# A change to a kernel

A Trainium2 kernel in raw Bass. Each change is traced through the code before it is run; then its result is given, and at the end why.

## The inputs

From the reference program:

~~~python
D_MODEL = 1024
BATCH = 1
SEQ = 512
DEPTH = 2
N_A_LAYERS = DEPTH // 2
N_B_LAYERS = DEPTH - N_A_LAYERS
EPS = 1e-5
N_MOD = 9
D_FF = 2816
FFN_HALF = 0.5
SSM_EXPAND = 2
D_INNER = SSM_EXPAND * D_MODEL
SSM_HEADDIM = 64
SSM_HEADS = D_INNER // SSM_HEADDIM
SSM_GROUPS = 8
SSM_STATE = 128
CONV_WIDTH = 4
CHUNK = 128
CONV_DIM = D_INNER + 2 * SSM_GROUPS * SSM_STATE
IN_PROJ_DIM = D_INNER + CONV_DIM + SSM_HEADS
ATT_HEADS = 16
KV_HEADS = 4
HEAD_DIM = 64
WINDOW = 128
kernel_name = "yoco_mamba2_swa_sink_macaron_adaln"
_drawn_inputs = setup_inputs
def setup_inputs(seed: int = 0) -> dict:
    key = jax.random.key(seed)
    ks = jax.random.split(key, 32)
    f32 = jnp.float32
    nrm = lambda k, shape, s: jax.random.normal(k, shape, f32) * s
    D = D_MODEL
    dt0 = jnp.exp(jax.random.uniform(ks[10], (N_A_LAYERS, SSM_HEADS), f32,
                                     np.log(1e-3), np.log(1e-1)))
    dt_bias = dt0 + jnp.log(-jnp.expm1(-dt0))
    return {
        "x": nrm(ks[0], (BATCH, SEQ, D), 1.0),
        "c": nrm(ks[1], (BATCH, D), 1.0),
        "ffn_norm_w": 1.0 + nrm(ks[2], (DEPTH, 2, D), 0.02),
        "ffn_w_gu": nrm(ks[3], (DEPTH, 2, D, 2 * D_FF), D ** -0.5),
        "ffn_w_down": nrm(ks[4], (DEPTH, 2, D_FF, D), D_FF ** -0.5),
        "mod_w": nrm(ks[5], (DEPTH, D, N_MOD * D), 0.5 * D ** -0.5),
        "mod_b": nrm(ks[6], (DEPTH, N_MOD * D), 0.02),
        "mix_norm_w": 1.0 + nrm(ks[7], (DEPTH, D), 0.02),
        "ssm_w_in": nrm(ks[8], (N_A_LAYERS, D, IN_PROJ_DIM), D ** -0.5),
        "ssm_conv_w": nrm(ks[9], (N_A_LAYERS, CONV_WIDTH, CONV_DIM), CONV_WIDTH ** -0.5),
        "ssm_conv_b": nrm(ks[11], (N_A_LAYERS, CONV_DIM), 0.02),
        "ssm_dt_bias": dt_bias,
        "ssm_a_log": jnp.log(jax.random.uniform(ks[12], (N_A_LAYERS, SSM_HEADS), f32, 1.0, 16.0)),
        "ssm_d": 1.0 + nrm(ks[13], (N_A_LAYERS, SSM_HEADS), 0.1),
        "ssm_norm_w": 1.0 + nrm(ks[14], (N_A_LAYERS, D_INNER), 0.02),
        "ssm_w_out": nrm(ks[15], (N_A_LAYERS, D_INNER, D), D_INNER ** -0.5),
        "kv_norm_w": 1.0 + nrm(ks[16], (D,), 0.02),
        "kv_mod_w": nrm(ks[17], (D, 2 * D), 0.5 * D ** -0.5),
        "kv_mod_b": nrm(ks[18], (2 * D,), 0.02),
        "w_kv": nrm(ks[19], (D, 2 * KV_HEADS * HEAD_DIM), D ** -0.5),
        "b_kv": nrm(ks[20], (2 * KV_HEADS * HEAD_DIM,), 0.02),
        "attn_w_q": nrm(ks[21], (N_B_LAYERS, D, ATT_HEADS * HEAD_DIM), D ** -0.5),
        "attn_b_q": nrm(ks[22], (N_B_LAYERS, ATT_HEADS * HEAD_DIM), 0.02),
        "attn_sinks": nrm(ks[23], (N_B_LAYERS, ATT_HEADS), 0.5),
        "attn_w_o": nrm(ks[24], (N_B_LAYERS, ATT_HEADS * HEAD_DIM, D), (ATT_HEADS * HEAD_DIM) ** -0.5),
        "attn_b_o": nrm(ks[25], (N_B_LAYERS, D), 0.02),
        "final_norm_w": 1.0 + nrm(ks[26], (D,), 0.02),
    }
def setup_inputs(seed=0):
    import zlib
    import numpy as np
    out = dict(_drawn_inputs(seed))
    spreads = {}
    factors = {'ffn_norm_w': 8.0,
     'mix_norm_w': 6.58,
     'ssm_conv_b': 21.217,
     'ssm_d': 200.0,
     'ssm_norm_w': 26.613,
     'kv_norm_w': 21.356,
     'kv_mod_b': 8.0,
     'b_kv': 64.0,
     'attn_b_q': 8.0,
     'attn_sinks': 200.0,
     'attn_b_o': 64.0,
     'final_norm_w': 23.397}
    for name, (base, spread) in spreads.items():
        noise = np.random.default_rng([zlib.crc32(name.encode()), seed]).standard_normal(out[name].shape)
        drawn = base * np.exp(spread * noise) if base else spread * noise
        out[name] = __import__('jax').numpy.asarray(drawn.astype(out[name].dtype))
    for name, factor in factors.items():
        out[name] = (out[name] * factor).astype(out[name].dtype)
    return out
~~~

## The kernel

This version passes the check below. Parts that the changes do not touch are left out, as marked.

~~~python
from contextlib import ExitStack
import concourse.bass as bass
from concourse import mybir
F32 = mybir.dt.float32
F32R = mybir.dt.float32r
ALU = mybir.AluOpType
ACT = mybir.ActivationFunctionType
AX = mybir.AxisListType
P = 128
D = 1024
T = 512
DT = D // P
FF = 2816
FT = FF // P
DIN = 2048
HEADS, GROUPS, HPG, HDIM = 32, 8, 4, 64
NCH = T // P
KV, QH = 4, 16
EPS = 1e-5
MASKED = -3.0e38
RING = 4
ONE = 1
SLAB = 8 * P
GU_SLABS = 2 * FT
DOWN_SPJ = 3
FFN_SLABS = GU_SLABS + DOWN_SPJ * DT
IN_SLABS = 6 * GROUPS
OUT_SLABS = 2 * DT
KV_SLABS = 4
Q_SLABS = DT
O_SLABS = DT
S_FFN0 = 0
S_IN = S_FFN0 + FFN_SLABS
S_OUT = S_IN + IN_SLABS
S_FFN1 = S_OUT + OUT_SLABS
S_KV = S_FFN1 + FFN_SLABS
S_FFN2 = S_KV + KV_SLABS
S_Q = S_FFN2 + FFN_SLABS
S_O = S_Q + Q_SLABS
S_FFN3 = S_O + O_SLABS
SLABS = S_FFN3 + FFN_SLABS
(M_SH1A, M_SC1A, M_G1A, M_SHMA, M_SCMA, M_GMA, M_SH2A, M_SC2A, M_G2A, M_KVSH, M_KVSC,
 M_SH1B, M_SC1B, M_G1B, M_SHMB, M_SCMB, M_GMB, M_SH2B, M_SC2B, M_G2B) = range(20)
NMOD = 20
MOD_FIRST = 2
MOD_GU = GU_SLABS // 8
MOD_DOWN = 4
MOD_FFN = MOD_GU + MOD_DOWN
COLS = {}
_at = 0
for _name, _n in (("c", DT), ("modb", NMOD * DT), ("nw_ffn0", DT), ("nw_ffn1", DT), ("nw_ffn2", DT), ("nw_ffn3", DT),
                  ("nw_mix0", DT), ("nw_mix1", DT), ("nw_kv", DT), ("nw_final", DT), ("b_o", DT), ("b_q", DT),
                  ("b_k", 2)):
    COLS[_name] = (_at, _at + _n)
    _at += _n
NCOLS = _at
SSM_CONV = GROUPS * 4 * 5
NSSM = SSM_CONV + 16 + 16
NROWS_S = 2 * HEADS
NROWS_A = KV * HDIM + QH
def trunk(nc, w_stream, w_mod, w_dt, x_in, cols_in, ssm_cols_in, ssm_rows_in, att_rows_in, out):
    ctx = ExitStack()
    with ctx:
        def sem(name):
            return ctx.enter_context(nc.semaphore(name))
        def sb(stack, name, shape, dt=F32):
            return stack.enter_context(nc.sbuf_tensor(name, shape, dt))
        x = sb(ctx, "x_trunk", [P, DT, T])
        h_hi = sb(ctx, "h_hi", [P, DT, T], F32R)
        h_lo = sb(ctx, "h_lo", [P, DT, T], F32R)
        raw = sb(ctx, "raw", [P, RING, SLAB])
        w_hi_sb = sb(ctx, "w_hi_sb", [P, RING, SLAB], F32R)
        w_lo_sb = sb(ctx, "w_lo_sb", [P, RING, SLAB], F32R)
        tmp = sb(ctx, "tmp", [P, 2, T])
        sumsq = sb(ctx, "sumsq", [P, T])
        rstd = sb(ctx, "rstd", [P, T])
        ones = sb(ctx, "ones", [P, P])
        eps = sb(ctx, "eps", [P, 1])
        spare = sb(ctx, "spare", [P, 17])
        cols = sb(ctx, "cols", [P, NCOLS])
        mod = sb(ctx, "mod", [P, NMOD, DT])
        c_act = sb(ctx, "c_act", [P, DT])
        scale_col = sb(ctx, "scale_col", [P, DT])
        gate_col = sb(ctx, "gate_col", [P, DT])
        def col(name):
            return cols[:, COLS[name][0]:COLS[name][1]]
        with ExitStack() as s:
            mod_raw = sb(s, "mod_raw", [P, 2, D])
            mod_acc = sb(s, "mod_acc", [P, D])
            a_hi = sb(s, "a_hi", [P, FT, T], F32R)
            a_lo = sb(s, "a_lo", [P, FT, T], F32R)
        with ExitStack() as s:
            sb(s, "gap0", [P, 3 * D])
            first_mod = sb(s, "first_mod", [P, 8 * MOD_FIRST, D])
            first_sq = sb(s, "first_sq", [P, DT, T])
        with ExitStack() as s:
            y_hi = sb(s, "y_hi", [P, 16, T], F32R)
            y_lo = sb(s, "y_lo", [P, 16, T], F32R)
            xs = sb(s, "xs", [P, 2, 2, T])
            bc = sb(s, "bc", [P, 2, 2, T])
            zs = sb(s, "zs", [P, 2, T])
            ssm_cols = sb(s, "ssm_cols", [P, NSSM])
            dt_tok = sb(s, "dt_tok", [P, NCH, HEADS])
            a_tok = sb(s, "a_tok", [P, NCH, HEADS])
            dd_tok = sb(s, "dd_tok", [P, NCH, HEADS])
            a_hi_tok = sb(s, "a_hi_tok", [P, NCH, HEADS], F32R)
            a_lo_tok = sb(s, "a_lo_tok", [P, NCH, HEADS], F32R)
            after_r = sb(s, "after_r", [P, P], F32R)
            ones_r = sb(s, "ones_r", [P, P], F32R)
            upto = sb(s, "upto", [P, P])
            ident = sb(s, "ident", [P, P])
            with ExitStack() as r:
                wdt = sb(r, "wdt", [P, DT, HEADS])
                wdt_hi = sb(r, "wdt_hi", [P, DT, HEADS], F32R)
                wdt_lo = sb(r, "wdt_lo", [P, DT, HEADS], F32R)
                ssm_rows = sb(r, "ssm_rows", [P, NROWS_S])
                soft = sb(r, "soft", [P, 5, NCH * HEADS])
                after = sb(r, "after", [P, P])
            ta_hi = sb(s, "ta_hi", [P, HPG, P], F32R)
            ta_lo = sb(s, "ta_lo", [P, HPG, P], F32R)
            el = sb(s, "el", [P, HPG, P])
            ee = sumsq[:, :].rearrange("p (h l) -> p h l", h=HPG)
            gm_t = sb(s, "gm_t", [P, P])
            b_tok = sb(s, "b_tok", [P, P])
            x_pad = sb(s, "x_pad", [P, 2, 2, P])
            x_dec = sb(s, "x_dec", [P, HPG, HDIM])
            state = sb(s, "state", [P, 2, 2, P])
            chunk_dec = sb(s, "chunk_dec", [P, HPG])
        with ExitStack() as s:
            k_all = sb(s, "k_all", [P, 2, T])
            v_all = sb(s, "v_all", [P, NCH, KV * HDIM])
            att_rows = sb(s, "att_rows", [P, NROWS_A])
            with ExitStack() as r:
                sb(r, "gap", [P, 2 * D])
                hkv_hi = sb(r, "hkv_hi", [P, DT, T], F32R)
                hkv_lo = sb(r, "hkv_lo", [P, DT, T], F32R)
            q_all = sb(s, "q_all", [P, DT, T])
            q_cur = sb(s, "q_cur", [P, 2, T])
            k_pad = sb(s, "k_pad", [P, 2, P + T])
            v_pad = sb(s, "v_pad", [P, NCH, 2, P])
            o_hi = sb(s, "o_hi", [P, DT, T], F32R)
            o_lo = sb(s, "o_lo", [P, DT, T], F32R)
            probs = sb(s, "probs", [P, 3, 4, 2 * P])
            probs_t = sb(s, "probs_t", [P, 2, 4, P])
            mask = sb(s, "mask", [P, 2, 2, 2 * P])
            ident_a = sb(s, "ident_a", [P, P])
            bq8 = sb(s, "bq8", [P, DT])
            gb_o = sb(s, "gb_o", [P, DT])
            stat4 = sb(s, "stat4", [P, 3, 6, 4])
        bank = [ctx.enter_context(nc.psum_tensor(f"bank{i}", [P, T], F32)) for i in range(8)]
        raw_loaded = [sem(f"raw_loaded{i}") for i in range(RING)]
        w_hi, w_lo, slab_used = sem("w_hi"), sem("w_lo"), sem("slab_used")
        in_loaded, x_loaded, ssm_loaded, att_loaded = sem("in_loaded"), sem("x_loaded"), sem("ssm_loaded"), sem("att_loaded")
        consts, c_ready = sem("consts"), sem("c_ready")
        mod_loaded = [sem("mod_loaded0"), sem("mod_loaded1")]
        first_loaded = [sem(f"first_loaded{i}") for i in range(8 * MOD_FIRST)]
        first_sq_ready = sem("first_sq_ready")
        mod_step, mod_mm, mod_col = sem("mod_step"), sem("mod_mm"), sem("mod_col")
        col_step = sem("col_step")
        ss_step, sq_ready, x_ready, stat_done, rs_step = (
            sem("ss_step"), sem("sq_ready"), sem("x_ready"), sem("stat_done"), sem("rs_step"))
        t_ready, h_hi_ready, h_lo_ready = sem("t_ready"), sem("h_hi_ready"), sem("h_lo_ready")
        silu_done, a_ready, a_hi_ready, a_lo_ready = (
            sem("silu_done"), sem("a_ready"), sem("a_hi_ready"), sem("a_lo_ready"))
        out_ready, out_stored = sem("out_ready"), sem("out_stored")
        block = ctx.enter_context(nc.Block())
        def load_slab(sp, n, slot):
            sp.wait_ge(w_lo, n - RING + 1)
            sp.dma_start(raw[:, slot, :], w_stream[n]).then_inc(raw_loaded[slot], 16)
        def prep_hi(act, b4, l, width=SLAB):
            s = l % RING
            act.wait_ge(raw_loaded[s], 16 * (b4 + l // RING) + 16)
            act.wait_ge(slab_used, 4 * b4 + l + 1)
            nc.scalar.activation(w_hi_sb[:, s, 0:width], raw[:, s, 0:width], ACT.Copy).then_inc(w_hi, 1)
        def prep_lo(dve, b4, l, width=SLAB):
            s = l % RING
            dve.wait_ge(w_hi, 4 * b4 + l + 1)
            nc.vector.tensor_tensor(w_lo_sb[:, s, 0:width], raw[:, s, 0:width], w_hi_sb[:, s, 0:width],
                                    ALU.subtract).then_inc(w_lo, 1)
        def product3(ps, s_hi, s_lo, m_hi, m_lo, start, stop):
            nc.tensor.matmul(ps, s_hi, m_hi, start=start, stop=False)
            nc.tensor.matmul(ps, s_hi, m_lo, start=False, stop=False)
            return nc.tensor.matmul(ps, s_lo, m_hi, start=False, stop=stop)
        def use_slab(pe, b4, l, ps, m_hi, m_lo, k0=0, tiles=8, ktiles=8, ready=None):
            s = l % RING
            pe.wait_ge(w_lo, 4 * b4 + l + 1)
            for k in range(tiles):
                if ready is not None:
                    ready(k0 + k)
                w = slice(k * P, (k + 1) * P)
                mm = product3(ps, w_hi_sb[:, s, w], w_lo_sb[:, s, w], m_hi[:, k0 + k, :], m_lo[:, k0 + k, :],
                              k0 + k == 0, k0 + k == ktiles - 1)
            mm.then_inc(slab_used, 1)
        def use_pair(pe, b4, l, banks, m_hi, m_lo, ready=None):
            for k in range(8):
# ... lines 196 to 206 left out
        def mod_block(dve, v, k, first=False):
# ... lines 208 to 213 left out
            if k == 0:
                if not first or v > 0:
                    dve.wait_ge(mod_mm, v)
                nc.vector.tensor_scalar(mod_acc[:, :], w, c_act[:, 0:1], None, ALU.mult).then_inc(mod_step, 1)
            else:
                dve.wait_ge(mod_step, 8 * v + k)
                nc.vector.scalar_tensor_tensor(mod_acc[:, :], w, c_act[:, k:k + 1], mod_acc[:, :],
                                               ALU.mult, ALU.add).then_inc(mod_step, 1)
        def mod_sum(pe, v, first=False):
            pe.wait_ge(mod_step, 8 * v + 8)
            if not first:
                pe.wait_ge(mod_col, v)
            for j in range(DT):
                mm = nc.tensor.matmul(bank[7][:, j:j + 1], mod_acc[:, j * P:(j + 1) * P], ones[:, 0:1],
                                      start=True, stop=True)
            mm.then_inc(mod_mm, 1)
        def mod_collect(dve, v):
            dve.wait_ge(mod_mm, v + 1)
            b = cols[:, COLS["modb"][0]:COLS["modb"][1]].rearrange("p (v j) -> p v j", j=DT)
            nc.vector.tensor_tensor(mod[:, v, :], bank[7][:, 0:DT], b[:, v, :], ALU.add).then_inc(mod_col, 1)
        def load_mod(sp, m, slot, first=False):
            if not first:
                sp.wait_ge(mod_step, m - 1)
            sp.dma_start(mod_raw[:, slot, :], w_mod[m]).then_inc(mod_loaded[slot], 16)
        def square(act, st, j):
            nc.scalar.activation(tmp[:, 0, :], x[:, j, :], ACT.Square).then_inc(sq_ready, 1)
        def clear_sum(dve):
            nc.vector.memset(sumsq[:, :], 0.0)
            nc.vector.memset(tmp[:, 0, :], 0.0).then_inc(ss_step, 1)
        def add_square(dve, st, j):
            dve.wait_ge(sq_ready, ONE + 8 * (st - 1) + j)
            dve.wait_ge(ss_step, 9 * (st - 1) + j + 1)
            nc.vector.tensor_tensor(sumsq[:, :], sumsq[:, :], tmp[:, 0, :], ALU.add).then_inc(ss_step, 1)
        def stat_tensor(pe, st):
            pe.wait_ge(ss_step, 9 * st)
            nc.tensor.matmul(bank[6][:, :], ones[:, :], sumsq[:, :], start=True, stop=False)
            pe.wait_ge(sq_ready, ONE + 8 * st)
            nc.tensor.matmul(bank[6][:, :], ones[:, :], tmp[:, 0, :], start=False, stop=True).then_inc(stat_done, 1)
        def rstd_scalar(act, st):
            nc.scalar.activation(spare[:, 10 + st:11 + st], eps[:, 0:1], ACT.Ln)
            act.wait_ge(stat_done, st + 1)
            nc.scalar.activation(rstd[:, :], bank[6][:, :], ACT.Ln, bias=eps[:, 0:1], scale=1.0 / D).then_inc(rs_step, 1)
            act.wait_ge(rs_step, 2 * st + 1)
            nc.scalar.activation(rstd[:, :], rstd[:, :], ACT.Exp, scale=-0.5).then_inc(rs_step, 1)
        def columns_vector(dve, count, sc, w):
            nc.vector.scalar_tensor_tensor(scale_col[:, :], mod[:, sc, :], 1.0, w, ALU.add, ALU.mult).then_inc(col_step, 1)
            dve.wait_ge(col_step, count)
        def norm_vector(dve, st, hs, sh, hi, lo):
            def rest(j):
                dve.wait_ge(h_hi_ready, 8 * hs + j + 1)
                nc.vector.scalar_tensor_tensor(lo[:, j, :], tmp[:, j % 2, :], mod[:, sh, j:j + 1], hi[:, j, :],
                                               ALU.add, ALU.subtract).then_inc(h_lo_ready, 1)
            dve.wait_ge(rs_step, 2 * st + 2)
            for j in range(DT):
                if 8 * hs + j > 1:
                    dve.wait_ge(h_lo_ready, 8 * hs + j - 1)
                nc.vector.scalar_tensor_tensor(tmp[:, j % 2, :], x[:, j, :], scale_col[:, j:j + 1], rstd[:, :],
                                               ALU.mult, ALU.mult).then_inc(t_ready, 1)
                if j:
                    rest(j - 1)
            rest(DT - 1)
        def norm_scalar(act, hs, sh, hi):
            for j in range(DT):
                act.wait_ge(t_ready, 8 * hs + j + 1)
                nc.scalar.activation(hi[:, j, :], tmp[:, j % 2, :], ACT.Identity, bias=mod[:, sh, j:j + 1],
                                     ).then_inc(h_hi_ready, 1)
        def project_turns(eng, body, last, turn):
            turns = DT // body
            if not last:
                with eng.Fori(0, turns) as i:
                    turn(i, False)
            else:
                with eng.Fori(0, turns - 1) as i:
                    turn(i, False)
                turn(turns - 1, True)
        def widths(l, spj):
            return 6 * P if spj == DOWN_SPJ and l % spj == spj - 1 else SLAB
        def project_tensor(pe, n0, ktiles, spj, body, m_hi, m_lo, ready, st, last=False, mod0=None):
            def turn(i, _):
                b4 = n0 // 4 + i * (body * spj // RING)
                for jj in range(body):
                    if spj == 1:
                        pe.wait_ge(x_ready, 8 * (st - 1) + body * i + jj - 1)
                    for s in range(spj):
                        if mod0 is not None and jj % 2 == 1 and s == spj - 1:
                            mod_sum(pe, mod0 + 2 * i + jj // 2)
                        use_slab(pe, b4, jj * spj + s, bank[4 + jj % 2][:, :], m_hi, m_lo, 8 * s,
                                 min(8, ktiles - 8 * s), ktiles, ready if jj == 0 else None)
            project_turns(pe, body, last, turn)
            stat_tensor(pe, st)
        def project_scalar(act, n0, spj, body, st, last=False):
            def turn(i, end):
                b4 = n0 // 4 + i * (body * spj // RING)
                for jj in range(body):
                    for s in range(spj):
                        l = jj * spj + s + 2
                        if not end or l < body * spj:
                            prep_hi(act, b4, l, widths(l, spj))
                    j = body * i + jj
                    act.wait_ge(x_ready, 8 * (st - 1) + j + 1)
                    square(act, st, j)
            project_turns(act, body, last, turn)
# ... lines 316 to 341 left out
        def ffn_turns(eng, mod0, turn):
            turns = FT // 2
            if mod0 is None:
                with eng.Fori(0, turns) as i:
                    turn(i, None, 0)
            else:
                with eng.Fori(0, MOD_GU) as v:
                    for part in range(2):
                        turn(2 * v + part, mod0 + v, part)
                turn(turns - 1, None, 0)
        def down_mod(mod0):
            return None if mod0 is None else mod0 + MOD_GU
        def ffn_tensor(pe, k, n0, hs, st, mod0=None, last=False):
            def turn(i, v, part):
                b4 = n0 // 4 + i
                for u in range(2):
                    use_pair(pe, b4, 2 * u, bank[2 * u:2 * u + 2], h_hi, h_lo,
                             (lambda j: pe.wait_ge(h_lo_ready, 8 * hs + j + 1)) if u == 0 else None)
                if part == 1:
                    mod_sum(pe, v)
            ffn_turns(pe, mod0, turn)
            project_tensor(pe, n0 + GU_SLABS, FT, DOWN_SPJ, 4, a_hi, a_lo,
                           lambda f: pe.wait_ge(a_lo_ready, ONE + FT * k + f + 1), st, last, down_mod(mod0))
        def ffn_scalar(act, k, n0, st, mod0=None, last=False):
            def turn(i, v, part):
                b4 = n0 // 4 + i
                for u in range(2):
                    f = 2 * i + u
                    prep_hi(act, b4, 2 * u + 2)
                    prep_hi(act, b4, 2 * u + 3)
                    act.wait_ge(slab_used, RING + 4 * b4 + 2 * u + 1)
                    act.wait_ge(a_ready, ONE + FT * k + f)
                    nc.scalar.activation(tmp[:, 0, :], bank[2 * u][:, :], ACT.Silu).then_inc(silu_done, 1)
                    act.wait_ge(a_ready, ONE + FT * k + f + 1)
                    nc.scalar.activation(a_hi[:, f, :], tmp[:, 1, :], ACT.Copy).then_inc(a_hi_ready, 1)
            ffn_turns(act, mod0, turn)
            project_scalar(act, n0 + GU_SLABS, DOWN_SPJ, 4, st, last)
        def ffn_vector(dve, k, n0, g, st, mod0, cols_before, last=False):
# ... lines 380 to 398 left out
            dve.wait_ge(mod_col, g + 1)
            nc.vector.tensor_scalar(gate_col[:, :], mod[:, g, :], 0.5, None, ALU.mult).then_inc(col_step, 1)
            dve.wait_ge(col_step, cols_before + 1)
            project_vector(dve, n0 + GU_SLABS, DOWN_SPJ, 4, lambda j: gate_col[:, bass.ds(j, 1)], st, last,
                           down_mod(mod0))
        wdt_split, dtp_done, soft_act, soft_dve, dec_done = (
# ... lines 405 to 416 left out
        cb = bank[4][:, 3 * P:4 * P]
        chunk = [slice(c * P, (c + 1) * P) for c in range(NCH)]
        def scan_a_tensor(pe, g, pp, c):
            if c == 0:
                pe.wait_ge(silu_x, 4 * g + 4)
            for i in range(2):
                nc.tensor.transpose(bank[4][:, i * P:(i + 1) * P], xs[:, pp, i, chunk[c]], ident[:, :])
            nc.tensor.transpose(bank[4][:, 2 * P:3 * P], bc[:, pp, 0, chunk[c]], ident[:, :])
            nc.tensor.matmul(cb, bc[:, pp, 0, chunk[c]], bc[:, pp, 1, chunk[c]], start=True, stop=True).then_inc(turned, 1)
            pe.wait_ge(ta_ready, 4 * g + c + 1)
            for n, (tri, ready) in enumerate(((after_r, seg_ready), (ones_r, sum_ready))):
                for part in (ta_hi, ta_lo):
                    mm = nc.tensor.matmul(bank[5 + n][:, :], tri[:, :], part[:, :, :].rearrange("p h l -> p (h l)"),
                                          start=(part is ta_hi), stop=(part is ta_lo))
                mm.then_inc(ready, 1)
        def scan_b_tensor(pe, g, c):
# ... lines 433 to 435 left out
            for pair in range(2):
                ps = bank[2 + pair][:, chunk[c]]
                for r in range(2):
                    mm = nc.tensor.matmul(ps, x_pad[:, r, pair, :], el[:, 2 * pair + r, :],
                                          start=(r == 0), stop=(c == 0 and r == 1))
                if c:
                    for r in range(2):
                        mm = nc.tensor.matmul(ps, state[:, r, pair, :], ee[:, 2 * pair + r, :],
                                              start=False, stop=(r == 1))
            mm.then_inc(y_done, 1)
            if c < NCH - 1:
                nc.tensor.matmul(bank[7][:, 0:HPG * HDIM], b_tok[:, :], x_dec[:, :, :].rearrange("p h d -> p (h d)"),
                                 start=True, stop=True).then_inc(st_done, 1)
        def ssm_tensor(pe):
# ... lines 450 to 453 left out
            for k in range(DT):
                mm = product3(bank[4][0:HEADS, :], wdt_hi[:, k, :], wdt_lo[:, k, :], h_hi[:, k, :], h_lo[:, k, :],
                              k == 0, k == DT - 1)
            mm.then_inc(dtp_done, 1)
            use_slab(pe, n4, 2, bank[2][:, :], h_hi, h_lo)
            pe.wait_ge(soft_act, 1)
            pe.wait_ge(ssm_consts, 6)
            for c in range(NCH):
                mm = nc.tensor.transpose(bank[5][:, c * HEADS:(c + 1) * HEADS], rstd[0:HEADS, chunk[c]],
                                         ident[0:HEADS, 0:HEADS])
            mm.then_inc(dtp_done, 1)
            use_slab(pe, n4, 3, bank[3][:, :], h_hi, h_lo)
            pe.wait_ge(soft_dve, SOFT_A + 1)
            nc.tensor.matmul(bank[5][:, 0:NCH * HEADS], after[:, :], a_tok[:, :, :].rearrange("p c h -> p (c h)"),
                             start=True, stop=True).then_inc(dec_done, 1)
            def group(i, pp, last=False):
                g = 2 * i + pp
                b4 = n4 + 1 + 3 * i
                def slab(s):
                    if s < 2:
                        pe.wait_ge(conv_step, 3 * (4 * g + 3 + s))
                    elif s < 4:
                        pe.wait_ge(z_read, 2 * g + s - 1)
                    else:
                        pe.wait_ge(conv_step, 3 * (4 * g + 1 + s))
                    use_slab(pe, b4, 6 * pp + s, bank[s % 2][:, :], h_hi, h_lo)
                slab(0)
                scan_a_tensor(pe, g, pp, 0)
                slab(1)
                for c in range(NCH):
                    if c and not last:
                        slab(c + 1)
# ... lines 486 to 489 left out
                    scan_b_tensor(pe, g, c)
                    if c < NCH - 1:
                        scan_a_tensor(pe, g, pp, c + 1)
                if not last:
                    slab(5)
                for t in range(2):
                    pe.wait_ge(gsq_ready, 2 * g + t + 1)
                    mm = nc.tensor.matmul(bank[7][:, :], ones[:, :], zs[:, t, :], start=(t == 0), stop=(t == 1))
                mm.then_inc(gstat_done, 1)
            with pe.Fori(0, GROUPS // 2 - 1) as i:
# ... lines 500 to 503 left out
            def turn(i, first):
                for part in range(1 if first else 0, 2):
                    for jj in range(2):
                        if part == 0:
                            pe.wait_ge(x_ready, 8 + 2 * i - 1 + jj)
                        use_slab(pe, S_OUT // 4 + i, 2 * part + jj, bank[jj][:, :], y_hi, y_lo, 8 * part, 8, 16,
                                 (lambda f: pe.wait_ge(y_lo_ready, ONE + f + 1)) if first else None)
# ... lines 511 to 514 left out
        SOFT_A = 17
        def conv_cols(g, t, tap):
            v = ssm_cols[:, 0:SSM_CONV].rearrange("p (g t k) -> p g t k", g=GROUPS, t=4)
            return v[:, g, t, tap:tap + 1]
        def conv_tile(pp, t):
            return xs[:, pp, t, :] if t < 2 else bc[:, pp, t - 2, :]
        def conv_scalar(act, g, pp, t, used, ps):
            act.wait_ge(slab_used, used)
            nc.scalar.activation(conv_tile(pp, t), ps, ACT.Identity, bias=conv_cols(g, t, 4),
                                 scale=conv_cols(g, t, 3)).then_inc(conv_init, 1)
        def conv_vector(dve, g, pp, t, ps):
            y = conv_tile(pp, t)
            dve.wait_ge(conv_init, 4 * g + t + 1)
            for back in range(1, 4):
                if back > 1:
                    dve.wait_ge(conv_step, 3 * (4 * g + t) + back - 1)
                nc.vector.scalar_tensor_tensor(y[:, back:], ps[:, 0:T - back], conv_cols(g, t, 3 - back),
                                               y[:, back:], ALU.mult, ALU.add).then_inc(conv_step, 1)
        def silu_tiles(act, g, pp, tiles):
            for t in tiles:
                act.wait_ge(conv_step, 3 * (4 * g + t + 1))
                nc.scalar.activation(conv_tile(pp, t), conv_tile(pp, t), ACT.Silu).then_inc(silu_x, 1)
        def ssm_scalar(act):
# ... lines 538 to 546 left out
            act.wait_ge(dtp_done, 1)
            nc.scalar.activation(rstd[0:HEADS, :], bank[4][0:HEADS, :], ACT.Copy).then_inc(soft_act, 1)
            act.wait_ge(soft_dve, 2)
            nc.scalar.activation(soft[:, 2, :], soft[:, 1, :], ACT.Exp).then_inc(soft_act, 1)
            nc.scalar.activation(ssm_rows[:, HEADS:2 * HEADS], ssm_rows[:, HEADS:2 * HEADS], ACT.Exp).then_inc(soft_act, 1)
            conv_scalar(act, 0, 0, 2, RING + S_IN + 3, bank[2][:, :])
            conv_scalar(act, 0, 0, 3, RING + S_IN + 4, bank[3][:, :])
            silu_tiles(act, 0, 0, range(4))
            act.wait_ge(dec_done, 1)
            nc.scalar.activation(a_hi_tok[:, :, :], a_tok[:, :, :], ACT.Copy)
            nc.scalar.activation(after_r[:, :], after[:, :], ACT.Copy)
            nc.scalar.activation(ones_r[:, :], ones[:, :], ACT.Copy)
            nc.scalar.activation(dd_tok[:, :, :].rearrange("p c h -> p (c h)"), bank[5][:, 0:NCH * HEADS],
                                 ACT.Exp).then_inc(soft_act, 1)
            def group(i, pp, last=False):
# ... lines 562 to 564 left out
                def z_copy(t):
                    act.wait_ge(slab_used, used + t + 1)
                    if t == 0:
                        act.wait_ge(gstat_done, ONE + g)
                    nc.scalar.activation(zs[:, t, :], bank[t][:, :], ACT.Copy).then_inc(z_read, 1)
                def scan(c):
                    act.wait_ge(seg_ready, 4 * g + c + 1)
                    nc.scalar.activation(el[:, :, :].rearrange("p h l -> p (h l)"), bank[5][:, :],
                                         ACT.Exp).then_inc(el_ready, 1)
                    act.wait_ge(sum_ready, 4 * g + c + 1)
                    nc.scalar.activation(sumsq[:, :], bank[6][:, :],
                                         ACT.Exp).then_inc(ee_ready, 1)
                for s in range(6):
# ... lines 578 to 599 left out
                act.wait_ge(gstat_done, ONE + g + 1)
                nc.scalar.activation(rstd[:, :], bank[7][:, :], ACT.Ln, bias=eps[:, 0:1],
                                     scale=1.0 / (2 * P)).then_inc(grs_step, 1)
                act.wait_ge(grs_step, 2 * g + 1)
# ... lines 604 to 612 left out
            def turn(i, first):
                b4 = S_OUT // 4 + i
                if not first:
                    prep_hi(act, b4, 2)
                    prep_hi(act, b4, 3)
                for jj in range(2):
                    prep_hi(act, b4, 4 + jj)
                    act.wait_ge(x_ready, 8 + 2 * i + jj + 1)
                    square(act, 2, 2 * i + jj)
# ... lines 622 to 624 left out
        def ssm_vector(dve):
# ... lines 626 to 628 left out
            def link(ins):
                step[0] += 1
                ins.then_inc(soft_dve, 1)
                dve.wait_ge(soft_dve, step[0])
# ... lines 633 to 640 left out
            v, na, e, sv, s2 = (soft[:, q, :] for q in range(5))
            dtv = dt_tok[:, :, :].rearrange("p c h -> p (c h)")
            bias = ssm_rows[:, 0:HEADS].unsqueeze(1).broadcast_to([P, NCH, HEADS])
            dve.wait_ge(dtp_done, 2)
            link(nc.vector.tensor_tensor(v.rearrange("p (c h) -> p c h", c=NCH),
                                         bank[5][:, 0:NCH * HEADS].rearrange("p (c h) -> p c h", c=NCH), bias, ALU.add))
            link(nc.vector.scalar_tensor_tensor(na, v, -1.0, v, ALU.mult, ALU.min))
            dve.wait_ge(soft_act, 2)
# ... lines 649 to 659 left out
            ea = ssm_rows[:, HEADS:2 * HEADS].unsqueeze(1).broadcast_to([P, NCH, HEADS])
            nc.vector.scalar_tensor_tensor(a_tok[:, :, :], dt_tok[:, :, :], -1.0, ea, ALU.mult, ALU.mult).then_inc(soft_dve, 1)
            dve.wait_ge(soft_dve, SOFT_A + 1)
            conv_vector(dve, 0, 0, 2, bank[2])
            conv_vector(dve, 0, 0, 3, bank[3])
            dve.wait_ge(soft_act, 4)
            nc.vector.tensor_tensor(a_lo_tok[:, :, :], a_tok[:, :, :], a_hi_tok[:, :, :], ALU.subtract).then_inc(soft_dve, 1)
            nc.vector.tensor_tensor(dd_tok[:, :, :], dd_tok[:, :, :], dt_tok[:, :, :], ALU.mult).then_inc(soft_dve, 1)
            nc.vector.memset(x_pad[:, :, :, :], 0.0).then_inc(soft_dve, 1)
            nc.vector.memset(state[:, :, :, :], 0.0).then_inc(soft_dve, 1)
            dve.wait_ge(soft_dve, SOFT_A + 5)
            dve.wait_ge(ssm_consts, 6)
            def by_head(tok, c, g):
                return tok[:, c, :].rearrange("p (g h) -> p g h", h=HPG)[:, g, :]
            def decays(g, c):
                u = upto[:, :].unsqueeze(1).broadcast_to([P, HPG, P])
                for ta, tok in ((ta_hi, a_hi_tok), (ta_lo, a_lo_tok)):
                    a = by_head(tok, c, g).unsqueeze(2).broadcast_to([P, HPG, P])
                    op = nc.vector.tensor_tensor(ta[:, :, :], u, a, ALU.mult)
                op.then_inc(ta_ready, 1)
            def group(i, pp, last=False):
                g = 2 * i + pp
                b4 = n4 + 1 + 3 * i
                def mix(c):
# ... lines 684 to 692 left out
                    nc.vector.tensor_copy(b_tok[:, :], bank[4][:, 2 * P:3 * P])
                    nc.vector.tensor_tensor(gm_t[:, :], cb, upto[:, :], ALU.mult).then_inc(g_ready, 1)
                    dve.wait_ge(g_ready, 4 * g + c + 1)
                    dve.wait_ge(el_ready, 4 * g + c + 1)
                    nc.vector.tensor_tensor(el[:, :, :], el[:, :, :], gm_t[:, :].unsqueeze(1).broadcast_to([P, HPG, P]),
                                            ALU.mult)
                    dve.wait_ge(ee_ready, 4 * g + c + 1)
                    nc.vector.tensor_copy(chunk_dec[:, :], ee[:, :, P - 1]).then_inc(cd_ready, 1)
                    dve.wait_ge(cd_ready, 4 * g + c + 1)
                    nc.vector.tensor_tensor(ee[:, :, :], ee[:, :, :],
# ... lines 703 to 718 left out
                for s in range(6):
# ... lines 720 to 729 left out
                    if s == 1:
                        prep_lo(dve, b4, 6 * pp + 2)
                        prep_lo(dve, b4, 6 * pp + 3)
                dve.wait_ge(y_done, 4 * g + NCH)
                dve.wait_ge(silu_z, 2 * g + 2)
                dve.wait_ge(y_lo_ready, ONE + 2 * g)
# ... lines 736 to 762 left out
            def turn(i, first):
                b4 = S_OUT // 4 + i
                if not first:
                    prep_lo(dve, b4, 2)
                    prep_lo(dve, b4, 3)
                for jj in range(2):
                    j = 2 * i + jj
                    prep_lo(dve, b4, 4 + jj)
                    add_square(dve, 2, j)
                    dve.wait_ge(slab_used, RING + 4 * b4 + 3 + jj)
                    nc.vector.scalar_tensor_tensor(x[:, j, :], bank[jj][:, :], mod[:, M_GMA, bass.ds(j, 1)], x[:, j, :],
                                                   ALU.mult, ALU.add).then_inc(x_ready, 1)
# ... lines 775 to 778 left out
        def kv_tensor(pe):
            n4 = S_KV // 4
            ready = lambda j: pe.wait_ge(h_lo_ready, 8 * 3 + j + 1)
            use_pair(pe, n4, 0, bank[0:2], hkv_hi, hkv_lo, ready)
            for l in range(2, 4):
                pe.wait_ge(w_lo, 4 * n4 + l + 1)
                for c in range(NCH):
                    for k in range(DT):
                        w = slice(k * P, (k + 1) * P)
                        mm = product3(bank[l][:, chunk[c]], hkv_hi[:, k, chunk[c]], hkv_lo[:, k, chunk[c]],
                                      w_hi_sb[:, l, w], w_lo_sb[:, l, w], k == 0, k == DT - 1)
                mm.then_inc(slab_used, 1)
        def kv_scalar(act):
            n4 = S_KV // 4
            prep_hi(act, n4, 2)
            prep_hi(act, n4, 3)
            norm_scalar(act, 4, M_SH1B, h_hi)
            for l in range(2):
                act.wait_ge(slab_used, RING + S_KV + l + 1)
                b = COLS["b_k"][0] + l
                nc.scalar.activation(k_all[:, l, :], bank[l][:, :], ACT.Identity, bias=cols[:, b:b + 1]).then_inc(k_ready, 1)
            prep_hi(act, n4, 4)
            prep_hi(act, n4, 5)
        def kv_vector(dve):
# ... lines 803 to 810 left out
            for l in range(2, 4):
                dve.wait_ge(slab_used, RING + S_KV + l + 1)
                o = slice((l - 2) * P, (l - 1) * P)
                nc.vector.tensor_tensor(v_all[:, :, o], bank[l][:, :].rearrange("p (c d) -> p c d", c=NCH),
                                        att_rows[:, o].unsqueeze(1).broadcast_to([P, NCH, P]), ALU.add).then_inc(v_ready, 1)
        att_consts, bq_ready, q_ready, gb_step = sem("att_consts"), sem("bq_ready"), sem("q_ready"), sem("gb_step")
        pad_ready, q_cur_ready, scored = sem("pad_ready"), sem("q_cur_ready"), sem("scored")
# ... lines 818 to 843 left out
            def turn(kt, n):
                half = n % 2
                pe.wait_ge(normed, 8 * kt + n + 1)
                for ab in range(2):
                    for b in range(2):
                        for part in range(2):
                            if half == 0 and b == 0 and part == 0:
                                continue
                            mm = nc.tensor.transpose(bank[4 + ab][:, (2 * b + part) * P:(2 * b + part + 1) * P],
                                                     probs[:, n % 3, 2 * ab + b, part * P:(part + 1) * P], ident_a[:, :])
                    mm.then_inc(probs_turned, 1)
# ... lines 855 to 889 left out
            def copy_q(kt, tt):
                if tt >= 2:
                    act.wait_ge(scored, ONE + 2 * (8 * kt + 2 * tt - 2))
                else:
                    act.wait_ge(scored, ONE + 16 * kt)
                nc.scalar.activation(q_cur[:, tt % 2, :], q_all[:, 4 * kt + tt, :], ACT.Copy).then_inc(q_cur_ready, 1)
            def exponentials(kt, n):
                u = 8 * kt + n
                st = stat4[:, n % 3, :, :]
                act.wait_ge(max_step, 4 * u + 4)
                for m in range(4):
                    nc.scalar.activation(probs[:, n % 3, m, :], probs[:, n % 3, m, :], ACT.Exp, bias=st[:, 1, m:m + 1],
                                         accum_out=st[:, 3, m:m + 1]).then_inc(exp_ready, 1)
                nc.scalar.activation(st[:, 2, :], st[:, 2, :], ACT.Exp).then_inc(sink_exp, 1)
            def turned(kt, n):
                lo = P if n % 2 == 0 else 0
                for ab in range(2):
                    act.wait_ge(probs_turned, 2 * (8 * kt + n) + ab + 1)
                    nc.scalar.activation(probs_t[:, ab, :, :].rearrange("p n q -> p (n q)")[:, lo:],
                                         bank[4 + ab][:, lo:], ACT.Copy).then_inc(pt_ready, 1)
            def output_hi(kt, tt):
                act.wait_ge(o_done, ONE + 8 * kt + 2 * tt + 2)
                nc.scalar.activation(o_hi[:, 4 * kt + tt, :], bank[6 + tt % 2][:, :], ACT.Copy).then_inc(o_hi_ready, 1)
# ... lines 913 to 927 left out
        def att_vector(dve):
            b = COLS["b_q"][0]
            nc.vector.tensor_scalar(bq8[:, :], cols[:, b:b + DT], HDIM ** -0.5, None, ALU.mult).then_inc(bq_ready, 1)
            nc.vector.tensor_tensor(gb_o[:, :], mod[:, M_GMB, :], col("b_o"), ALU.mult).then_inc(gb_step, 1)
            dve.wait_ge(gb_step, 1)
            with dve.Fori(0, 2) as i:
# ... lines 934 to 941 left out
            def pads(kt):
                for ab in range(2):
                    half = slice(ab * HDIM, (ab + 1) * HDIM)
                    nc.vector.tensor_copy(k_pad[half, ab, P:], k_all[half, kt, :]).then_inc(pad_ready, 1)
                dve.wait_ge(o_done, ONE + 8 * kt)
                v = v_all[:, :, :].rearrange("p c (k d) -> p c k d", k=2)
                for ab in range(2):
                    half = slice(ab * HDIM, (ab + 1) * HDIM)
                    op = nc.vector.tensor_copy(v_pad[:, :, ab, half], v[:, :, kt, half])
                op.then_inc(pad_ready, 1)
# ... lines 952 to 985 left out
            def output_lo(kt, tt):
                dve.wait_ge(o_hi_ready, 4 * kt + tt + 1)
                nc.vector.tensor_tensor(o_lo[:, 4 * kt + tt, :], bank[6 + tt % 2][:, :], o_hi[:, 4 * kt + tt, :],
                                        ALU.subtract).then_inc(o_lo_ready, 1)
# ... lines 990 to 1007 left out
        def _(sp):
            sp.dma_start(cols[:, :], cols_in).then_inc(in_loaded, 16)
            for m in range(8 * MOD_FIRST):
                sp.dma_start(first_mod[:, m, :], w_mod[m]).then_inc(first_loaded[m], 16)
# ... lines 1012 to 1020 left out
                def gu_turn(i, blocks):
                    for u in range(2):
                        for q in range(2):
                            if blocks:
                                load_mod(sp, 4 * i + (m0 + 2 * u + q), q)
                            load_slab(sp, 4 * i + (n0 + 2 * u + q), (n0 + 2 * u + q) % RING)
# ... lines 1027 to 1029 left out
                def down_turn(i, last):
                    for jj in range(4):
                        for q in range(3 if jj % 2 else 5):
                            k = 8 * (jj // 2) + 5 * (jj % 2) + q
                            if not last or k < 14:
                                load_mod(sp, 16 * i + (m0 + 8 * MOD_GU + k), k % 2)
                            if q < DOWN_SPJ:
                                l = n0 + GU_SLABS + DOWN_SPJ * jj + q
                                load_slab(sp, 4 * DOWN_SPJ * i + l, l % RING)
                for i in range(2):
                    down_turn(i, i == 1)
            def slabs(n0, n1):
                whole = (n1 - n0) // RING
                with sp.Fori(0, whole) as i:
                    for q in range(RING):
                        load_slab(sp, 4 * i + (n0 + q), (n0 + q) % RING)
                for n in range(n0 + whole * RING, n1):
                    load_slab(sp, n, n % RING)
            slabs_and_mods(6, 8 * mods0 + 2)
            sp.wait_ge(slab_used, RING + S_IN)
            sp.dma_start(ssm_cols[:, :], ssm_cols_in).then_inc(ssm_loaded, 16)
            sp.dma_start(wdt[:, :, :].rearrange("p k h -> p (k h)"), w_dt).then_inc(ssm_loaded, 16)
            sp.dma_start(ssm_rows[:, :], ssm_rows_in.partition_broadcast(P)).then_inc(ssm_loaded, 16)
# ... lines 1053 to 1056 left out
            slabs_and_mods(S_FFN1 + 6, 8 * mods1 + 2)
            sp.wait_ge(mod_mm, NMOD)
            sp.dma_start(att_rows[:, :], att_rows_in.partition_broadcast(P)).then_inc(att_loaded, 16)
            slabs(S_KV + 6, SLABS)
# ... lines 1061 to 1065 left out
        def _(pool):
            nc.gpsimd.memset(ones[:, :], 1.0).then_inc(slab_used, RING)
            nc.gpsimd.memset(eps[:, :], EPS).then_inc(consts, 1)
            for n, starts_at_one in enumerate((sq_ready, a_ready, a_lo_ready, y_lo_ready, gstat_done, q_ready, scored, masked,
                                               o_done, o_lo_ready)):
                nc.gpsimd.memset(spare[:, n:n + 1], 0.0).then_inc(starts_at_one, 1)
            pool.wait_ge(slab_used, RING + S_IN)
            pool.wait_ge(a_lo_ready, ONE + FT)
# ... lines 1074 to 1084 left out
            nc.gpsimd.memset(ident_a[:, :], 0.0).then_inc(att_consts, 1)
            nc.gpsimd.memset(k_pad[:, :, :], 0.0).then_inc(att_consts, 1)
            nc.gpsimd.memset(v_pad[:, :, :, :], 0.0).then_inc(att_consts, 1)
            pool.wait_ge(att_consts, 4)
            nc.gpsimd.affine_select(out=ident_a[:, :], in_=ident_a[:, :], compare_op=ALU.not_equal, fill=1.0, base=0,
# ... lines 1090 to 1099 left out
        def _(act):
            act.wait_ge(in_loaded, 16)
            nc.scalar.activation(c_act[:, :], col("c"), ACT.Silu).then_inc(c_ready, 1)
            act.wait_ge(x_loaded, 16)
            for j in range(DT):
# ... lines 1105 to 1182 left out
    def tiles(w):
        kt, nt = w.shape[0] // P, w.shape[1] // P
        return np.ascontiguousarray(w.reshape(kt, P, nt, P).transpose(2, 1, 0, 3)).reshape(nt, P, kt * P)
    def cut(w, per):
        n, _, width = w.shape
        full = np.zeros((n, P, per * SLAB), w.dtype)
        full[:, :, :width] = w
        return full.reshape(n, P, per, SLAB).transpose(0, 2, 1, 3).reshape(n * per, P, SLAB)
    def ffn(layer, half):
        gu = i["ffn_w_gu"][layer, half]
        pairs = np.stack([tiles(gu[:, :FF]), tiles(gu[:, FF:])], 1).reshape(GU_SLABS, P, SLAB)
        return [pairs, cut(tiles(i["ffn_w_down"][layer, half]), DOWN_SPJ)]
    def columns(v):
        return v.reshape(-1, P).T
    w_in = i["ssm_w_in"][0]
    z, xbc = tiles(w_in[:, :DIN]), tiles(w_in[:, DIN:DIN + DIN + 2 * GROUPS * P])
    def group_order(t, g):
        return [t[2 * g], t[2 * g + 1], t[16 + g], t[24 + g]]
# ... lines 1201 to 1215 left out
    cols = np.concatenate([columns(v) for v in (
        i["c"], mod_b, i["ffn_norm_w"][0, 0], i["ffn_norm_w"][0, 1], i["ffn_norm_w"][1, 0], i["ffn_norm_w"][1, 1],
        i["mix_norm_w"][0], i["mix_norm_w"][1], i["kv_norm_w"], i["final_norm_w"], i["attn_b_o"][0],
        i["attn_b_q"][0][feats], i["b_kv"][:KV * HDIM])], 1)
    taps = np.concatenate([i["ssm_conv_w"][0], i["ssm_conv_b"]], 0).reshape(5, 32, P)
    taps = np.stack([np.stack(group_order(taps.transpose(1, 2, 0), g)) for g in range(GROUPS)])
    ssm_cols = np.concatenate([taps.transpose(2, 0, 1, 3).reshape(P, SSM_CONV),
                               columns(np.repeat(i["ssm_d"][0], HDIM)), columns(i["ssm_norm_w"][0])], 1)
# ... lines 1224 to 1228 left out
def kernel(**inputs):
    import numpy as np
    import concourse.bacc as bacc
    from concourse.bass_utils import run_bass_kernel_spmd
    arrays = lay_out({k: np.asarray(v) for k, v in inputs.items()})
    nc = bacc.Bacc("TRN2", target_bir_lowering=False, num_devices=1)
    args = [nc.dram_tensor(n, a.shape, mybir.dt.from_np(a.dtype), kind="ExternalInput").ap() for n, a in arrays.items()]
    out = nc.dram_tensor("trunk_out", (P, DT, T), F32, kind="ExternalOutput").ap()
    trunk(nc, *args, out)
    r = run_bass_kernel_spmd(nc, [arrays], core_ids=[0])
    got = r.results[0]["trunk_out"]
    return got.transpose(2, 1, 0).reshape(1, T, D)
~~~

## The check

Each version is built for the chip and then run in the instruction-level simulator with its race detector on. The run must end, and the outputs must be finite and agree with the reference within bounds. A version can fail by a data race, a semaphore race, a deadlock, NaN or inf, wrong values, a read of memory that it has not written, or a refusal by the build. The simulator fills memory that was never written with NaN and refuses most reads of bytes that still belong to an earlier tile.

## Change 1, to the kernel above

~~~diff
--- before.py
+++ after.py
@@ -58,6 +58,8 @@
 NSSM = SSM_CONV + 16 + 16
 NROWS_S = 2 * HEADS
 NROWS_A = KV * HDIM + QH
+FIRST_LINE = 480
+STAGES = 25968
 def trunk(nc, w_stream, w_mod, w_dt, x_in, cols_in, ssm_cols_in, ssm_rows_in, att_rows_in, out):
     ctx = ExitStack()
     with ctx:
@@ -65,6 +67,14 @@
             return ctx.enter_context(nc.semaphore(name))
         def sb(stack, name, shape, dt=F32):
             return stack.enter_context(nc.sbuf_tensor(name, shape, dt))
+        eps = sb(ctx, "eps", [P, 1])
+        spare = sb(ctx, "spare", [P, 17])
+        cols = sb(ctx, "cols", [P, NCOLS])
+        mod = sb(ctx, "mod", [P, NMOD, DT])
+        c_act = sb(ctx, "c_act", [P, DT])
+        scale_col = sb(ctx, "scale_col", [P, DT])
+        gate_col = sb(ctx, "gate_col", [P, DT])
+        sb(ctx, "to_line", [P, FIRST_LINE - (8 + 24 + NCOLS + 6 + NMOD * DT + 3 * DT)])
         x = sb(ctx, "x_trunk", [P, DT, T])
         h_hi = sb(ctx, "h_hi", [P, DT, T], F32R)
         h_lo = sb(ctx, "h_lo", [P, DT, T], F32R)
@@ -74,14 +84,6 @@
         tmp = sb(ctx, "tmp", [P, 2, T])
         sumsq = sb(ctx, "sumsq", [P, T])
         rstd = sb(ctx, "rstd", [P, T])
-        ones = sb(ctx, "ones", [P, P])
-        eps = sb(ctx, "eps", [P, 1])
-        spare = sb(ctx, "spare", [P, 17])
-        cols = sb(ctx, "cols", [P, NCOLS])
-        mod = sb(ctx, "mod", [P, NMOD, DT])
-        c_act = sb(ctx, "c_act", [P, DT])
-        scale_col = sb(ctx, "scale_col", [P, DT])
-        gate_col = sb(ctx, "gate_col", [P, DT])
         def col(name):
             return cols[:, COLS[name][0]:COLS[name][1]]
         with ExitStack() as s:
@@ -99,16 +101,6 @@
             xs = sb(s, "xs", [P, 2, 2, T])
             bc = sb(s, "bc", [P, 2, 2, T])
             zs = sb(s, "zs", [P, 2, T])
-            ssm_cols = sb(s, "ssm_cols", [P, NSSM])
-            dt_tok = sb(s, "dt_tok", [P, NCH, HEADS])
-            a_tok = sb(s, "a_tok", [P, NCH, HEADS])
-            dd_tok = sb(s, "dd_tok", [P, NCH, HEADS])
-            a_hi_tok = sb(s, "a_hi_tok", [P, NCH, HEADS], F32R)
-            a_lo_tok = sb(s, "a_lo_tok", [P, NCH, HEADS], F32R)
-            after_r = sb(s, "after_r", [P, P], F32R)
-            ones_r = sb(s, "ones_r", [P, P], F32R)
-            upto = sb(s, "upto", [P, P])
-            ident = sb(s, "ident", [P, P])
             with ExitStack() as r:
                 wdt = sb(r, "wdt", [P, DT, HEADS])
                 wdt_hi = sb(r, "wdt_hi", [P, DT, HEADS], F32R)
@@ -119,34 +111,47 @@
             ta_hi = sb(s, "ta_hi", [P, HPG, P], F32R)
             ta_lo = sb(s, "ta_lo", [P, HPG, P], F32R)
             el = sb(s, "el", [P, HPG, P])
-            ee = sumsq[:, :].rearrange("p (h l) -> p h l", h=HPG)
+            x_pad = sb(s, "x_pad", [P, 2, 2, P])
+            state = sb(s, "state", [P, 2, 2, P])
             gm_t = sb(s, "gm_t", [P, P])
             b_tok = sb(s, "b_tok", [P, P])
-            x_pad = sb(s, "x_pad", [P, 2, 2, P])
             x_dec = sb(s, "x_dec", [P, HPG, HDIM])
-            state = sb(s, "state", [P, 2, 2, P])
+            after_r = sb(s, "after_r", [P, P], F32R)
+            ones_r = sb(s, "ones_r", [P, P], F32R)
+            upto = sb(s, "upto", [P, P])
+            ident = sb(s, "ident", [P, P])
+            dt_tok = sb(s, "dt_tok", [P, NCH, HEADS])
+            a_tok = sb(s, "a_tok", [P, NCH, HEADS])
+            dd_tok = sb(s, "dd_tok", [P, NCH, HEADS])
+            a_hi_tok = sb(s, "a_hi_tok", [P, NCH, HEADS], F32R)
+            a_lo_tok = sb(s, "a_lo_tok", [P, NCH, HEADS], F32R)
+            ssm_cols = sb(s, "ssm_cols", [P, NSSM])
             chunk_dec = sb(s, "chunk_dec", [P, HPG])
+            ee = sumsq[:, :].rearrange("p (h l) -> p h l", h=HPG)
         with ExitStack() as s:
             k_all = sb(s, "k_all", [P, 2, T])
             v_all = sb(s, "v_all", [P, NCH, KV * HDIM])
             att_rows = sb(s, "att_rows", [P, NROWS_A])
+            sb(s, "to_line_a", [P, D - NROWS_A])
             with ExitStack() as r:
-                sb(r, "gap", [P, 2 * D])
+                sb(r, "gap", [P, D])
                 hkv_hi = sb(r, "hkv_hi", [P, DT, T], F32R)
                 hkv_lo = sb(r, "hkv_lo", [P, DT, T], F32R)
             q_all = sb(s, "q_all", [P, DT, T])
             q_cur = sb(s, "q_cur", [P, 2, T])
-            k_pad = sb(s, "k_pad", [P, 2, P + T])
-            v_pad = sb(s, "v_pad", [P, NCH, 2, P])
             o_hi = sb(s, "o_hi", [P, DT, T], F32R)
             o_lo = sb(s, "o_lo", [P, DT, T], F32R)
             probs = sb(s, "probs", [P, 3, 4, 2 * P])
             probs_t = sb(s, "probs_t", [P, 2, 4, P])
             mask = sb(s, "mask", [P, 2, 2, 2 * P])
+            k_pad = sb(s, "k_pad", [P, 2, P + T])
+            v_pad = sb(s, "v_pad", [P, NCH, 2, P])
             ident_a = sb(s, "ident_a", [P, P])
             bq8 = sb(s, "bq8", [P, DT])
             gb_o = sb(s, "gb_o", [P, DT])
             stat4 = sb(s, "stat4", [P, 3, 6, 4])
+        sb(ctx, "stages", [P, STAGES])
+        ones = sb(ctx, "ones", [P, P])
         bank = [ctx.enter_context(nc.psum_tensor(f"bank{i}", [P, T], F32)) for i in range(8)]
         raw_loaded = [sem(f"raw_loaded{i}") for i in range(RING)]
         w_hi, w_lo, slab_used = sem("w_hi"), sem("w_lo"), sem("slab_used")
~~~

### Trace

1. Hunks in order.
- Two constants are added, FIRST_LINE = 480 and STAGES = 25968.
- `eps` through `gate_col` move ahead of `x`, followed by a filler `to_line`.
- The old small-buffer block, with `ones`, is removed there.
- In the SSM stage, the constants move from before the scoped `wdt`..`after` group to after `state`; `x_pad` and `state` move directly behind `el`; the `ee` alias line moves.
- In the attention stage, filler `to_line_a` is added, `gap` shrinks to D, and `k_pad`/`v_pad` move behind `mask`.
- A reservation `stages` and then `ones` come last.
- No instruction, semaphore, bank or shape of a used buffer changes.

2. Resident space, in floats per partition. NCOLS is 8+160+32+16+8+8+8+8+2 = 250, so its 32-byte padding is 6. The filler is 480 - (8+24+250+6+160+24) = 8, a positive width. `x` to `rstd` is 6×4096 + 1024 + 512 + 512 = 26624. The stage base is 27104; before it was 26624 + 128 + 472 = 27224. Every stage buffer shifts with the base.

3. Is `ones` inside some stage's range? Stage sizes:
- FFN 2048+1024+11264+11264 = 25600.
- First 3072+16384+4096 = 23552.
- SSM ends with `chunk_dec` at 25928 (padded).
- Attention ends at 24024.

All are below 25968, so `ones`, at 27104+25968 = 53072, overlaps none. It is still written by `nc.gpsimd.memset(ones[:, :], 1.0)`, and `stages` is never accessed.

4. Does the total fit? 53200 floats are 212800 bytes. The Trainium skill's SBUF page gives about 208 KiB usable after the DMA scratch, which is 212992 bytes. The former peak was 27224+25928 = 53152 floats, 212608 bytes. The growth is 192 bytes and under 200 bytes remain. Any small allocation by the builder would eat into that; no printed line shows one. This is thin but fits as summed.

5. SSM overlays, offsets from the stage base. The scoped group starts at 21504: `wdt` 21504, `wdt_hi` 21760, `wdt_lo` 22016, `ssm_rows` 22272, `soft` 22336, `after` 22976–23104. Then `ta_hi` 21504, `ta_lo` 22016, `el` 22528–23040, `x_pad` 23040–23552, `state` 23552. Formerly `gm_t` lay over the tail of `after`; now `x_pad` does.

6. Can the memset of `x_pad` hit `after` while it is still read? Its printed readers are the PE matmul with `after[:, :]`, which increments `dec_done`, and ACT's `activation(after_r[:, :], after[:, :], ACT.Copy)`, issued after `act.wait_ge(dec_done, 1)`. The printed `soft_act` increments are the `rstd` copy (1), two Exps (2, 3) and the `dd_tok` Exp (4). The Exp stands behind the `after_r` copy on ACT, whose queue the skill's PSUM page calls strict FIFO. DVE issues the memset only after `dve.wait_ge(soft_act, 4)`, so both reads precede it. That ordering is also what the `a_lo_tok` subtract relies on for `a_hi_tok`, which has no increment of its own.

7. Is a long-lived SSM constant overwritten by scratch? `gm_t` 24064, `b_tok` 24192, `x_dec` 24320, `after_r` 24576, `ones_r` 24704, `upto` 24832, `ident` 24960, `dt_tok` 25088 up to `ssm_cols` 25728–25920, `chunk_dec` 25920. They are disjoint from one another and from the scoped group, which ends at 23104.

8. FFN0 to SSM: `a_lo` spans 14336–25600, so `upto` and `ident` now lie over f = 20. The pool first waits `slab_used` RING + S_IN and `a_lo_ready` ONE + FT, covering all 22 tiles. The SSM loads wait on the same `slab_used`, which means every down slab was consumed. `y_hi` and `y_lo` keep offsets 0 and 8192, so the `mod_raw` overlap is unchanged.

9. Attention: `k_all` 0, `v_all` 1024, `att_rows` 2048–2320, filler to 3072. `hkv_hi` is 4096–8192 and `hkv_lo` 8192–12288, both inside `a_hi`, clear of the K/V data. FFN2 writes `a_hi` from 3072, above what must survive. The `att_rows` load waits `mod_mm` NMOD, so `mod_acc` is finished.

10. `q_all` 3072, `q_cur` 7168, `o_hi` 8192, `o_lo` 12288, `probs` 16384, `probs_t` 19456, `mask` 20480, `k_pad` 21504–22784, `v_pad` 22784–23808, `ident_a` 23808. Do early pool memsets strike live `a_lo`? `k_pad` and `v_pad` now cover f = 14 to 18; formerly they lay in `a_hi`. `ident_a` was at 23056, `a_lo` f = 17, and its memset precedes both. The pool's waits there are left out. One that drains all of FFN2 would cover either place; the printed lines show no partial wait.

11. FFN3 over attention buffers: on PE, FFN3's gate/up slabs follow the O-projection, so `o_hi`, `o_lo` and the pads are read first. `bq8` and `gb_o`, at 23936 and 23944, are written in `att_vector`, after FFN2's down results are consumed by DVE.

12. Weighing: the riskiest new access is the `x_pad` memset over `after`, closed by `dve.wait_ge(soft_act, 4)`. The narrow space total and the unseen pool waits remain as smaller risks. No printed line leads to a failure; the forecast is a pass.

Verdict before the run: it passes the check (chance of passing: 88 in 100).

### Result

The version passed the check. It also gave the right result on a Trainium2 chip.

## Why change 1 passed

A near version read memory that it had not written, or went out of bounds:

~~~text
RuntimeError: Attempt to read data for sbuf tensor ones (id: 27) accessed memory that's potentially conflicting with
  - a_lo_tok (line 68, 
~~~

From that version to this one:

~~~diff
--- before.py
+++ after.py
@@ -60,4 +60,5 @@
 NROWS_A = KV * HDIM + QH
 FIRST_LINE = 480
+STAGES = 25968
 def trunk(nc, w_stream, w_mod, w_dt, x_in, cols_in, ssm_cols_in, ssm_rows_in, att_rows_in, out):
     ctx = ExitStack()
@@ -74,5 +75,5 @@
         scale_col = sb(ctx, "scale_col", [P, DT])
         gate_col = sb(ctx, "gate_col", [P, DT])
-        sb(ctx, "to_line", [P, FIRST_LINE - (1 + 17 + NCOLS + NMOD * DT + 3 * DT)])
+        sb(ctx, "to_line", [P, FIRST_LINE - (8 + 24 + NCOLS + 6 + NMOD * DT + 3 * DT)])
         x = sb(ctx, "x_trunk", [P, DT, T])
         h_hi = sb(ctx, "h_hi", [P, DT, T], F32R)
@@ -91,5 +92,4 @@
             a_hi = sb(s, "a_hi", [P, FT, T], F32R)
             a_lo = sb(s, "a_lo", [P, FT, T], F32R)
-            ones = sb(s, "ones", [P, P])
         with ExitStack() as s:
             sb(s, "gap0", [P, 3 * D])
@@ -151,4 +151,6 @@
             gb_o = sb(s, "gb_o", [P, DT])
             stat4 = sb(s, "stat4", [P, 3, 6, 4])
+        sb(ctx, "stages", [P, STAGES])
+        ones = sb(ctx, "ones", [P, P])
         bank = [ctx.enter_context(nc.psum_tensor(f"bank{i}", [P, T], F32)) for i in range(8)]
         raw_loaded = [sem(f"raw_loaded{i}") for i in range(RING)]
~~~

The weak point is `ones`. The pool writes it once, in `nc.gpsimd.memset(ones[:, :], 1.0)`, yet `stat_tensor` and the group sum in `ssm_tensor` read it in later stages.

The stages overlay one another from one base, so `ones`, placed above that base here, must lie past the longest. FFN ends at float 25600, SSM at 25928 (rows padded to 32 bytes), attention at 24024. `sb(ctx, "stages", [P, STAGES])` reserves 25968, and `ones = sb(ctx, "ones", [P, P])` follows it. No stage reaches it.

The near version had `ones = sb(s, "ones", [P, P])` after `a_lo`, at 25600–25728. In the SSM stage `dt_tok` starts at 25088, and three more 128-float buffers put `a_lo_tok` at exactly 25600–25728. DVE's `a_lo_tok` subtract therefore replaces the ones. The message names this pair: a read of `ones` against `a_lo_tok`. The instruction that read is likely the `bank[7]` sum of `zs`, the first printed read of `ones` after that write.

The deciding rule comes from the code's overlay and the message: a buffer read across stages must not share bytes with anything that a stage writes between the buffer's write and its last read. On a chip the near version would likely sum with wrong weights (not run).

The trace in hindsight. The decisive step is 3: it forms all four stage ends and puts `ones` at 53072, beyond the longest stage. It does not say that FFN's end alone, 25600, would be too low. Recounted: base 27104, peak 53200 floats or 212800 bytes, just inside the about 208 KiB; the `x_pad` overlay and its `soft_act` count of 4 also hold.

Step 10 leaves the pool's waits before the pad memsets open, and step 11's order of attention against FFN2 and FFN3 rests on left-out lines. The pass settles the simulator's doubt there and the tight space at build; the chip run gave the right result.

To carry over. When a buffer read across overlaid stages is moved, compare its offset with the end of every stage, not just the stage it is declared beside.
